# A change to a kernel

A Trainium2 kernel in Tile. Each change is traced through the code before it is run; then its result is given, and at the end why.

## The inputs

From the reference program:

~~~python
D_MODEL = 1024
BATCH = 1
SEQ = 256
DEPTH = 1
CHUNK = 64
Q_BLOCK = 128
EPS = 1e-6
FOX_HEADS = 4
FOX_DIM = 128
GDN_HEADS = 4
GDN_DK = 128
GDN_DV = 128
GDN_CONV = 4
SB_HEADS = 4
SB_DIM = 128
MEM_TOKENS = 256
MEM_HEADS = 4
MEM_DIM = 128
D_FF = 2816
FFN_CONV = 3
N_BRANCH = 3
FOX_W = FOX_HEADS * FOX_DIM
GDN_KW = GDN_HEADS * GDN_DK
GDN_VW = GDN_HEADS * GDN_DV
SB_W = SB_HEADS * SB_DIM
MEM_W = MEM_HEADS * MEM_DIM
IN_SPLITS = (
    FOX_W, FOX_W, FOX_W, FOX_HEADS,
    GDN_KW, GDN_KW, GDN_VW, GDN_HEADS, GDN_HEADS, GDN_VW,
    SB_W, SB_W, SB_W,
    N_BRANCH * D_MODEL,
)
N_IN = sum(IN_SPLITS)
D_MIX = D_MODEL
N_ATTN_HEADS = 8
ATTN_HEAD_DIM = 64
D_ATTN = N_ATTN_HEADS * ATTN_HEAD_DIM
D_POOL = D_MIX - D_ATTN
POOL_WINDOWS = (2, 4, 8, 16)
N_POOL_GROUPS = len(POOL_WINDOWS)
POOL_GROUP_DIM = D_POOL // N_POOL_GROUPS
D_IN = 3 * D_ATTN + D_POOL
MOBA_BLOCK = 256
MOBA_TOPK = 3
Q_CHUNK = 32
N_MEM = 256
XA_HEADS = 4
XA_HEAD_DIM = D_MODEL // XA_HEADS
def setup_inputs(seed=0):
    out = dict(first_inputs(seed))
    for name, value in second_inputs(seed + 1).items():
        if name != "x":
            out[name + "_2"] = value
    return out
def setup_inputs(seed=0):
    import zlib
    import numpy as np
    out = dict(_drawn_inputs(seed))
    spreads = {}
    factors = {'norm_mix': 3.277,
     'fox_qnorm': 8.0,
     'fox_knorm': 8.0,
     'gdn_onorm': 6.936,
     'gate_bias': 8.0,
     'norm_xq': 8.0,
     'norm_mem': 8.0,
     'mq_norm': 8.0,
     'mk_norm': 8.0,
     'norm_ffn': 12.602,
     'ffn_conv_b': 24.774,
     'ffn1_pre_g_2': 64.0,
     'ffn1_post_g_2': 64.0,
     'mix_pre_g_2': 48.081,
     'pool_scale_2': 56.432,
     'mix_post_g_2': 54.945,
     'xa_pre_g_2': 8.0,
     'mem_g_2': 6.633,
     'xa_post_g_2': 63.22,
     'ffn2_pre_g_2': 64.0,
     'ffn2_post_g_2': 64.0}
    for name, (base, spread) in spreads.items():
        noise = np.random.default_rng([zlib.crc32(name.encode()), seed]).standard_normal(out[name].shape)
        drawn = base * np.exp(spread * noise) if base else spread * noise
        out[name] = __import__('jax').numpy.asarray(drawn.astype(out[name].dtype))
    for name, factor in factors.items():
        out[name] = (out[name] * factor).astype(out[name].dtype)
    return out
~~~

## The kernel

This version passes the check below. Parts that the changes do not touch are left out, as marked.

~~~python
import numpy as np
import concourse.bass as bass
import concourse.tile as tile
from concourse import mybir
F32 = mybir.dt.float32
F32R = mybir.dt.float32r
AF = mybir.ActivationFunctionType
ALU = mybir.AluOpType
AX = mybir.AxisListType
PSUM = bass.MemoryType.PSUM
P = 128
T = 256
D = 1024
DFF = 2816
NFF = DFF // P
NEG = -1.0e30
PRINT = True
EST = {}
SPLIT_AHEAD = 4
RAWS = 3
PMM = 3
SPLIT_SURE = 3
LAZY = 0.2
HEADS = 2
LIMIT = {"s2": 6, "pat": 5}
SLACK = 0.15
LN_EXP = "natural_log_exp_and_others"
def columns(entries):
    out, n = {}, 0
    for name, w in entries:
        out[name] = (n, w)
        n += w
    return out, n
VEC, NVEC = columns((
    ("eps1", 1), ("eps128", 1), ("eps4", 1), ("sgn", 1), ("rowbias", 1), ("alog", 1), ("norm_mix", 8),
    ("ones", P),
    ("norm_xq", 8), ("norm_mem", 8), ("norm_ffn", 8),
    ("ffn1_pre_g_2", 8), ("ffn1_post_g_2", 8), ("mix_pre_g_2", 8), ("mix_post_g_2", 8),
    ("xa_pre_g_2", 8), ("mem_g_2", 8), ("xa_post_g_2", 8), ("ffn2_pre_g_2", 8),
    ("ffn2_post_g_2", 8),
    ("gate_bias", 24), ("ffn_conv", 3 * 2 * NFF), ("ffn_conv_b", 2 * NFF), ("gdn_conv", 48),
    ("fox_qnorm", 1), ("fox_knorm", 1), ("mq_norm", 1), ("mk_norm", 1), ("gdn_onorm", 1),
    ("pool_scale_2", 4),
))
NVEC0 = VEC["ones"][0]
CON, NCON = columns((
    ("ident", P), ("rst", T), ("m1l", P), ("u1", P), ("uinc", P),
    ("y2", 64), ("y4", 64), ("y8", 64), ("y16", 64), ("y32", 64),
    ("negtri", P), ("negones", P), ("sb01", P), ("sbneg", 384),
    ("foxm", 384), ("alibi", 384), ("cnt", 4 * 16),
))
def const_tables():
    c = np.zeros((P, NCON), np.float32)
    def put(name, a):
        o, w = CON[name]
        c[:, o:o + w] = np.asarray(a, np.float32).reshape(P, w)
    i = np.arange(P)
    r, q = i[:, None], i[None, :]
    put("ident", r == q)
    rst = np.zeros((P, T))
    rst[0:4] = 1
    rst[64:68] = (np.arange(T) % 64 != 0)[None]
    put("rst", rst)
    put("m1l", (r // 2 == q // 2) & (r == q + 1))
    put("u1", (r // 2 == q // 2) & (q == r + 1))
    for s in (2, 4, 8, 16, 32):
        even = i[(i // s) % 2 == 0][None, :]
# ... lines 68 to 78 left out
    t = np.arange(16)
    put("cnt", np.broadcast_to(np.stack([1.0 / np.minimum(t + 1, w) for w in (2, 4, 8, 16)])
                               .astype(np.float32)[None], (P, 4, 16)))
    return c
class Pace:
    HOP = 0.13
    def __init__(self, nc):
# ... lines 86 to 97 left out
        self.vector = Queue(self, nc.vector, "dve")
        self.gpsimd = Queue(self, nc.gpsimd, "pool")
        self.sync = Queue(self, nc.sync, "dma")
    @staticmethod
    def cells(ap):
        row = ap.ap[0][0]
        lo = ap.offset % row if row else 0
        hi = lo + sum(s * (n - 1) for s, n in list(ap.ap)[1:])
        return ap.tensor.name, lo // 64, hi // 64
    def ready(self, *aps):
        t = 0.0
        for ap in aps:
            n, a, b = self.cells(ap)
            d = self.due.get(n, {})
            t = max([t] + [d.get(i, 0.0) for i in range(a, b + 1)])
        return t
    def issue(self, eng, op, args, kwargs):
        aps = [a for a in list(args) + list(kwargs.values()) if hasattr(a, "tensor")]
        if eng == "dma":
            out = args[0]
            n = 1
# ... lines 119 to 123 left out
        else:
            size = lambda a: int(np.prod([w for _, w in list(a.ap)[1:]]))
            n = max(size(a) for a in aps) if aps else 0
            cols = sum(1 for a in aps[1:] if size(a) == 1 and n > 1)
            start = max(self.free[eng], self.ready(*aps[1:]) + self.HOP if len(aps) > 1 else 0.0)
            if eng == "pe":
                n = size(args[0])
                rate = 1.2 if op == "transpose" else 2.4 if args[1].dtype == F32R else 0.6
                cost = n / rate + 2
                if op == "matmul":
                    cost = max(cost, size(args[1]) / (1.2 if rate > 1 else 0.6) + 1)
                start = max(self.free[eng], self.ready(*(args[1:3] if op == "matmul" else args[1:2])) + self.HOP)
            elif op == "preload_act_table_set":
                cost = 1283
            elif eng == "act":
                cost = 95 + n / 1.2 + 90 * cols
            elif eng == "dve":
                cost = 70 + n / 0.96 + 60 * cols
            else:
                cost = 46 if op == "memset" and n < 64 else 150 + n * 2.1
            if aps:
                start = max(start, self.base.get(args[0].tensor.name, 0.0))
            if eng == "pe":
                cost *= self.clock(start)
            end = start + cost / 1e3
            self.free[eng] = end
            if eng == "pe":
                end += 0.1
        outs = [args[0]] if args and hasattr(args[0], "tensor") else []
# ... lines 153 to 165 left out
    def clock(self, t):
        self.idles = [(a, b) for a, b in self.idles if b > t - 4.0]
        if t - self.free["pe"] > 0.05:
            self.idles.append((self.free["pe"], t))
        idle = sum(b - max(a, t - 4.0) for a, b in self.idles)
        if idle > 2.1:
            self.cold = 2
        elif idle < 0.4:
            self.cold = 1
        return self.cold
    def begin(self, tile, t):
        self.base[tile.tensor.name] = t
        return tile
    def tile(self, key, bufs, t):
        ring = self.rings.setdefault(key, [])
        if len(ring) >= bufs and key[1] in ("wh", "wl", "raw", "pmm", "sq", "rb", "s1", "row"):
            self.base[t.tensor.name] = self.used.get(ring[-bufs], 0.0) + self.HOP
        ring.append(t.tensor.name)
        return t
class Tiles:
    def __init__(self, pace, pool, bufs):
        self.pace, self.pool, self.bufs = pace, pool, bufs
    def tile(self, shape, dt, tag=None, bufs=None, name=None):
        kw = {k: v for k, v in (("tag", tag), ("bufs", bufs)) if v is not None}
        return self.pace.tile((id(self), tag or name), bufs or self.bufs, self.pool.tile(shape, dt, name=name, **kw))
class Queue:
    def __init__(self, pace, engine, name):
        self.pace, self.engine, self.eng = pace, engine, name
    def __getattr__(self, op):
        fn = getattr(self.engine, op)
        def call(*args, **kwargs):
            self.pace.issue(self.eng, op, args, kwargs)
            r = fn(*args, **kwargs)
            if PRINT:
                EST[r.ins.name] = self.pace.span
            return r
        return call
class Job:
    def __init__(self, loads, ncols, act, done, kind="a", need=None, full=None, ready=None, rev=False, late_lo=False):
        self.loads = loads
        self.ncols = ncols
# ... lines 207 to 209 left out
        self.need = need
        self.full = full
        self.ready = ready
        self.ps = None
# ... lines 214 to 217 left out
        k0 = 0
        for name, c, nk in loads:
            for ka in range(0, nk, kper):
                kb = min(nk, ka + kper)
                self.pieces.append({"src": (name, c, ka * ncols, kb * ncols), "k": (k0 + ka, k0 + kb)})
            k0 += nk
        if rev:
            self.pieces.reverse()
class Thread:
    def __init__(self, gen):
        self.gen, self.due = gen, 0.0
class Stream:
    def __init__(self, K):
        self.K = K
        self.pace = K.nc
        self.threads = []
        self.pending = []
        self.ld = self.sp = self.ahead = 0
        self.pcs = []
    def spawn(self, gen):
        th = Thread(gen)
        self.threads.append(th)
        self.advance(th)
        return th
    def advance(self, th):
        self.pace.last = 0.0
        try:
            t = next(th.gen)
        except StopIteration:
            self.threads.remove(th)
            return
        th.due = self.pace.last if t is None else t
    def join(self, *gens):
        ths = [self.spawn(g) for g in gens]
        while any(t in self.threads for t in ths):
            yield
    def step(self):
        self.pace.now = max(self.pace.now, self.pace.free["pe"])
        for th in list(self.threads):
            if th in self.threads and th.due <= self.pace.now + SLACK:
                self.advance(th)
        self.flush()
        if self.sp < self.ahead and max(self.pace.free["act"], self.pace.free["dve"]) <= self.pace.now + LAZY:
            self.split_to(self.sp + 1)
    def flush(self):
        while self.pending:
            j = self.pending[0]
            if j.ready is not None and not (j.ready.v is not None and self.pace.ready(j.ready.v) <= self.pace.now + SLACK):
                break
            self.pending.pop(0)
            j.done(j.ps)
# ... lines 269 to 283 left out
    def set_jobs(self, jobs):
        self.pcs = []
        for g in jobs:
            g = g if isinstance(g, list) else [g]
            for i in range(max(len(j.pieces) for j in g)):
                self.pcs += [(j, j.pieces[i]) for j in g if i < len(j.pieces)]
    def split_to(self, n):
        while self.sp < min(n, len(self.pcs)):
            self.load_to(self.sp + 1)
            self.K.split_weight(self.pcs[self.sp][1])
            self.sp += 1
            if self.ahead:
                self.load_to(self.sp + RAWS)
    def load_to(self, n):
        while self.ld < min(n, len(self.pcs)):
            self.K.load_weight(self.pcs[self.ld][1])
            self.ld += 1
    def run(self):
        begun = []
        for i, (job, pc) in enumerate(self.pcs):
            self.ahead = min(i + SPLIT_AHEAD, len(self.pcs))
            self.split_to(i + SPLIT_SURE)
            for cond, at in ((job.need, job.pieces[0]), (job.full, job.pieces[-1])):
                if cond is not None and pc is at:
                    self.idle(cond)
# ... lines 309 to 323 left out
class Kern:
    def __init__(self, tc, pools, aps):
        self.tc = tc
        self.nc = Pace(tc.nc)
        self.p = {n: Tiles(self.nc, pool, bufs) for n, (pool, bufs) in pools.items()}
        self.w = aps
        self.n = 0
        self.live = {k: [0.0] * m for k, m in LIMIT.items()}
    def nm(self, s):
        self.n += 1
        return f"{s}_{self.n}"
    def V(self, name, j=0):
        o, _ = VEC[name]
        return self.vec[:, o + j:o + j + 1]
    def ones(self):
        o, w = VEC["ones"]
        return self.vec[:, o:o + w]
    def C(self, name):
        o, w = CON[name]
        return self.con[:, o:o + w]
    def a4(self, dt=F32, tag="a4"):
        bufs = {"a4": 12, "g": 12, "sg": 2}[tag]
        return self.p["a"].tile([P, 4, T], dt, tag=tag, bufs=bufs, name=self.nm(tag))
    def g4(self):
        return self.a4(F32, "g")
    def room(self, **n):
        for k, m in n.items():
            while True:
                t = sorted(self.live[k])
                if len(t) >= m and t[m - 1] <= self.nc.now + SLACK:
                    break
                yield t[m - 1] if len(t) >= m else None
    def drop(self, **n):
        for k, m in n.items():
            self.live[k] += [self.nc.last + self.nc.HOP] * m
    def take(self, k):
        t = min(self.live[k])
        self.live[k].remove(t)
        return t
    def s2(self):
        t = self.take("s2")
        return self.nc.begin(self.p["s2"].tile([P, 2, T], F32, tag="s2", name=self.nm("s2")), t)
    def s1(self, tag="s1"):
        w = 16 + T if tag == "row" else T
        return self.p["s1"].tile([P, w], F32, tag=tag, name=self.nm(tag))
    def tiny(self, w):
        return self.p["tiny"].tile([P, w], F32, tag=f"tiny{w}", name=self.nm("tiny"))
    def pmm(self):
        return self.p["pmm"].tile([P, 2, T], F32, tag="pmm", name=self.nm("pmm"))
    def pat(self):
        t = self.take("pat")
        return self.nc.begin(self.p["pat"].tile([P, 512], F32, tag="pat", name=self.nm("pat")), t)
    def mm(self, out, lhsT, rhs, start, stop):
        return self.nc.tensor.matmul(out, lhsT, rhs, start=start, stop=stop, skip_group_check=True)
    def tt(self, out, a, b, op, eng=None):
        (eng or self.nc.vector).tensor_tensor(out, a, b, op=op)
    def table(self, name):
        self.nc.scalar.preload_act_table_set(name)
    def load_weight(self, pc):
        name, c, a, b = pc["src"]
        raw = self.p["raw"].tile([P, 1024], F32, tag="raw", name=self.nm("raw"))
        pc["raw"] = raw[:, :b - a]
        self.nc.sync.dma_start(pc["raw"], self.w[name][c][:, a:b])
    def split_weight(self, pc):
        _, _, a, b = pc["src"]
        m = b - a
        hi = self.p["wh"].tile([P, 1024], F32R, tag="wh", name=self.nm("wh"))[:, :m]
        lo = self.p["wl"].tile([P, 1024], F32R, tag="wl", name=self.nm("wl"))[:, :m]
        self.nc.scalar.activation(hi, pc["raw"], AF.Copy)
        self.nc.vector.tensor_tensor(lo, pc["raw"], hi.bitcast(F32), op=ALU.subtract)
        pc["hl"] = hi, lo
    def products(self, job, pc):
        nt = job.ncols // P if job.kind == "a" else 2
        if job.ps is None:
            job.ps = [self.pmm() for _ in range((nt + 1) // 2)]
        act = job.act()
        hi, lo = pc["hl"]
        ka, kb = pc["k"]
        first, last = pc is job.pieces[0], pc is job.pieces[-1]
        for i in ((0, 1, 2) if job.late_lo else (0, 2, 1)):
            for n in range(nt):
                out = job.ps[n // 2][:, n % 2, :]
                for k in range(ka, kb):
                    xh, xl = act(k)
                    if job.kind == "a":
                        s = (k - ka) * job.ncols + n * P
                        a, b = (lo if i == 1 else hi)[:, s:s + P], (xl if i == 2 else xh)
# ... lines 411 to 417 left out
    def new_act(self, nk, tag="a4"):
        n4 = (nk + 3) // 4
        his = [self.a4(F32R, tag) for _ in range(n4)]
        los = [self.a4(F32R, tag) for _ in range(n4)]
        def act(k):
            return his[k // 4][:, k % 4, :], los[k // 4][:, k % 4, :]
        return act
    def split_hi(self, act, k, src, g=None):
        if g is None:
            self.nc.scalar.activation(act(k)[0], src, AF.Copy)
        else:
            self.nc.scalar.activation(act(k)[0], src, AF.Copy, scale=g)
    def split_lo(self, act, k, src, g=None, eng=None):
        hi, lo = act(k)
        if g is None:
            self.tt(lo, src, hi.bitcast(F32), ALU.subtract, eng)
        else:
            self.nc.vector.scalar_tensor_tensor(lo, src, g, hi.bitcast(F32), op0=ALU.mult, op1=ALU.subtract)
    def split(self, act, k, src, g=None, lo_eng=None):
        self.split_hi(act, k, src, g)
        self.split_lo(act, k, src, g, lo_eng)
    def sq_begin(self):
        return {"acc": None, "left": 4, "adds": 2}
    def sq_add(self, st, src):
        q = self.p["sq"].tile([P, 2, T], F32, tag="sq", name=self.nm("sq"))
# ... lines 443 to 450 left out
        yield
        self.nc.gpsimd.tensor_tensor(st["acc"], st["acc"], q, op=ALU.add)
        st["adds"] -= 1
    def sq_rows(self, st, box, eps="eps1", scale=1.0 / D, urgent=False, col=False):
# ... lines 455 to 459 left out
        else:
            yield nc.ready(st["last"])
            nc.gpsimd.tensor_tensor(st["acc"], st["acc"], st["last"], op=ALU.add)
            one = self.s1()
            nc.gpsimd.tensor_tensor(one, st["acc"][:, 0, :], st["acc"][:, 1, :], op=ALU.add)
            parts = [one]
            yield
        yield from self.room(pat=1)
        ps = self.pat()
# ... lines 469 to 480 left out
        rb = self.p["rb"].tile([P, T + 2], F32, tag="rb", name=self.nm("rb"))
# ... lines 482 to 485 left out
    def headnorm(self, src, dst, g, scale, eps, a=0, b=4):
        nc = self.nc
        js = [slice(i, i + 2) for i in range(a, b, 2)]
        yield from self.room(s2=len(js))
# ... lines 490 to 508 left out
        yield
    def rb2(self, rb, n=2):
        return rb[:, None, 0:T].to_broadcast([P, n, T])
    def softmax_pv(self, src, kind, causal, scale, vs, outs):
# ... lines 513 to 524 left out
        yield from self.room(s2=1)
# ... lines 526 to 536 left out
        yield from self.room(pat=1)
# ... lines 538 to 544 left out
        yield from self.room(s2=1)
# ... lines 546 to 553 left out
        yield from self.room(pat=1)
# ... lines 555 to 562 left out
    def split_c(self, act, k, src):
        self.split_hi(act, k, src)
        yield
        self.split_lo(act, k, src)
        self.drop(pat=1)
def fox_head(K, h, q, k, v, crow, y):
    nc = K.nc
    yield from K.room(pat=1)
    ps = K.pat()
# ... lines 572 to 576 left out
    yield from K.room(s2=1)
    t = K.s2().rearrange("p a b -> p (a b)")[:, :384]
    nc.vector.scalar_tensor_tensor(t, ps[:, :384], P ** -0.5, K.C("foxm"), op0=ALU.mult, op1=ALU.add)
    K.drop(pat=1)
    po = []
    def outs():
        po.append(K.pat())
        return [(po[0][:, :T], 0)]
# ... lines 585 to 589 left out
    yield from K.room(pat=1)
    ps = K.pat()
# ... lines 592 to 595 left out
    yield from K.room(s2=2)
# ... lines 597 to 607 left out
    K.drop(s2=2)
    yield
    yield from K.room(s2=1)
    a = flat(K.s2())
    K.tt(a, z, K.C("sbneg"), ALU.add)
    K.drop(pat=1)
# ... lines 614 to 616 left out
    yield from K.room(pat=1)
# ... lines 618 to 620 left out
    K.drop(s2=1)
    yield
    yield from K.split_c(y, h, po[:, :T])
def mem_head(K, h, q, k, v, y):
    yield from K.room(pat=1)
    ps = K.pat()
    for qb in range(2):
        K.mm(ps[:, qb * T:qb * T + T], q[:, h, qb * P:qb * P + P], k[:, h, :], True, True)
    po = []
    def outs():
        po.append(K.pat())
        return [(po[0][:, :T], 0)]
    yield from K.softmax_pv(ps, "pat", False, P ** -0.5, lambda kb, j: v[:, kb, h * P:h * P + P], outs)
    yield from K.split_c(y, h, po[0][:, :T])
# ... lines 635 to 638 left out
    yield from K.room(pat=1)
    ps = K.pat()
# ... lines 641 to 643 left out
    yield from K.room(s2=1)
    t = K.s2().rearrange("p a b -> p (a b)")[:, :384]
    nc.vector.scalar_tensor_tensor(t, K.C("alibi"), 2.0 ** -(hh + 1), ps[:, :384], op0=ALU.mult, op1=ALU.add)
    K.drop(pat=1)
    def outs():
        if not po:
            po.append(K.pat())
        return [(po[0][hs, :T], 0)]
# ... lines 652 to 654 left out
    yield from K.room(pat=1)
    ps = K.pat()
# ... lines 657 to 661 left out
    def outs():
        po.append(K.pat())
        return [(po[0][:, j * T:j * T + T], j) for j in range(2)]
# ... lines 665 to 670 left out
    K.drop(pat=1)
class Gdn:
    def __init__(self, K):
        self.K = K
        self.gated = False
    def rows(self, ps, rb):
        K, nc = self.K, self.K.nc
        R = slice(0, 68)
# ... lines 679 to 693 left out
        self.cf = K.p["c"].tile([4, T], F32, name="cf")
        nc.vector.tensor_scalar(self.cf, c[0:4], -float(P) ** 0.5, None, op0=ALU.mult)
        tl = K.s1("row")[:, :T]
        G = slice(64, 68)
# ... lines 698 to 703 left out
    def v8(a):
        return a.rearrange("p h (t m) -> p (h t) m", t=2)
    def gates(self):
        K, nc = self.K, self.K.nc
        c, tl, v8 = self.c, self.tl, self.v8
        ident = K.C("ident")
        yield from K.room(pat=1)
# ... lines 711 to 716 left out
        cols = K.p["tiny"].tile([P, 4, 4, 2], F32, tag="cols", bufs=1, name=K.nm("cols"))
        pcv = pc.rearrange("p (a t m) -> p a m t", a=2, t=2)
        lb, gc, be, tail = (cols[:, i] for i in range(4))
# ... lines 720 to 722 left out
        K.drop(pat=1)
        nc.vector.tensor_tensor(be, lb, gc, op=ALU.add)
        yield
        ecol = K.p["tiny"].tile([P, 4, 4, 2], F32, tag="ecol", bufs=1, name=K.nm("ecol"))
# ... lines 727 to 729 left out
        yield from K.room(pat=1)
# ... lines 731 to 736 left out
        self.egl = K.p["tiny"].tile([P, 4, 4], F32, tag="egl", bufs=1, name=K.nm("egl"))
        nc.scalar.activation(self.egl, pg[:, :16].rearrange("p (h n) -> p h n", h=4), AF.Exp)
        K.drop(pat=1)
# ... lines 740 to 774 left out
    def conv(self, ypad, j, tap0, dst):
        K, nc = self.K, self.K.nc
        w = lambda h, i: K.V("gdn_conv", tap0 + h * 4 + i)
        for h in (2 * j, 2 * j + 1):
            nc.scalar.activation(dst[:, h, :], ypad[:, h, 4:260], AF.Copy, scale=w(h, 3))
        yield
        for i in (2, 1, 0):
            for h in (2 * j, 2 * j + 1):
                o = dst[:, h, :]
                nc.vector.scalar_tensor_tensor(o, ypad[:, h, 1 + i:257 + i], w(h, i), o, op0=ALU.mult, op1=ALU.add)
        yield
    def main(self, q, k, v):
        K, nc, v8 = self.K, self.K.nc, self.v8
# ... lines 788 to 834 left out
        for s in (2, 4, 8, 16, 32):
            halves = lambda a: a.rearrange("p i (b two s) -> p i b two s", two=2, s=s)
            flat = lambda a: a.rearrange("p i b s -> p (i b) s")
            Y = K.g4()
# ... lines 839 to 870 left out
        U, WT = K.g4(), K.g4()
# ... lines 872 to 884 left out
        O = K.g4()
        vn = K.g4().rearrange("p h (t m) -> p h t m", t=2)
        U4 = U.rearrange("p h (t m) -> p h t m", t=2)
        S = None
        for n in range(4):
# ... lines 890 to 922 left out
            if n < 3:
# ... lines 924 to 932 left out
                S = Sn
# ... lines 934 to 938 left out
        K.drop(s2=1)
# ... lines 940 to 943 left out
    def __init__(self):
        self.v = None
    def ready(self):
        return self.v is not None
def model(K, aps):
    nc = K.nc
    p = K.p
    st = K.st = Stream(K)
    jobs = []
    x = p["x"].tile([P, 8, T], F32, tag="x", name="x")
    done = set()
    has = lambda *names: (lambda: all(n in done for n in names))
    def job(loads, ncols, act, cb, **kw):
        jobs.append(Job(loads, ncols, act, cb, **kw))
    def weave(n):
        jobs[-n:] = [jobs[-n:]]
    def wait(*names):
        while not all(n in done for n in names):
            yield
    def group(name, n, cb):
        left = [n]
        def f(ps, j):
            cb(ps, j)
            done.add(f"{name}.{j}")
            left[0] -= 1
            if left[0] == 0:
                done.add(name)
        return f
    def mark(gen, name):
        yield from gen
        done.add(name)
    def fm(w, c0, n, act, rb, dst, name, scale=None, **kw):
        def put(ps, j):
            if scale is None:
                K.tt(dst(2 * j), ps[0], K.rb2(rb.v), ALU.mult)
            else:
                for i in range(2):
                    nc.vector.scalar_tensor_tensor(dst(2 * j)[:, i, :], ps[0][:, i, :], scale, rb.v[:, 0:T],
                                                   op0=ALU.mult, op1=ALU.mult)
        g = group(name, n, put)
        def one(j):
            job([(w, c0 + j, 8)], 256, lambda: act.v, lambda ps: g(ps, j), ready=rb, **kw)
        return one
    def tm(w, c0, n, act, rb, dst, name, **kw):
        def put(ps, j):
            for t in range(2):
                nc.scalar.activation(dst(j)[:, t, :], ps[0][:, t, :], AF.Copy, scale=rb.v[:, T + t:T + t + 1])
        g = group(name, n, put)
        def one(j):
            job([(w, c0 + j, 8)], 256, lambda: act.v, lambda ps: g(ps, j), kind="b", ready=rb, **kw)
        return one
    class Lazy:
        def __init__(self, make):
            self.make, self.t = make, None
        def __call__(self):
            if self.t is None:
                self.t = self.make()
            return self.t
    def pair_of(*lz):
        return lambda n: lz[n // 4]()[:, n % 4:n % 4 + 2, :]
    def tm_of(lz):
        return lambda j: lz().rearrange("p (t a) b -> p t (a b)", t=2)[:, :, 256 * j:256 * j + 256]
    def residual(loads_of, n, act, gain, need=None, full=None, col=False):
        nact, rb, sq = Box(), Box(), K.sq_begin()
        box = Box()
        left = [n]
        def part(q, m):
# ... lines 1011 to 1023 left out
            yield from K.sq_add(sq, xs)
        def cb(ps, j):
            if j == 0:
                K.table(LN_EXP)
                st.spawn(K.sq_rows(sq, rb, col=col))
            st.spawn(part(ps[0], 2 * j))
        for j in range(n):
            job(loads_of(j), 256, lambda: act.v, lambda ps, j=j: cb(ps, j), need=need, full=full)
        return nact, rb
    def post(loads_of, act, post_g, half, next_gain, need=None, full=None, col=False, rev=False, weave_n=0):
        nact, rb, sq = Box(), Box(), K.sq_begin()
        f = [Lazy(lambda: K.a4(tag="sg")) for _ in range(2)]
        fs = lambda n: f[n // 2]()[:, 2 * (n % 2):2 * (n % 2) + 2, :]
        xs = lambda n: x[:, 2 * n:2 * n + 2, :]
        left = [4]
        def chain():
            r, sq2 = Box(), K.sq_begin()
            yield from K.sq_rows(sq, r, "eps4" if half else "eps1", (4.0 if half else 1.0) / D, urgent=True)
            a = K.new_act(8) if next_gain else None
            if next_gain:
                st.spawn(K.sq_rows(sq2, rb, col=col))
            yield nc.ready(r.v)
            for n in (2, 3):
                K.tt(fs(n), fs(n), K.rb2(r.v), ALU.mult, nc.gpsimd)
            K.tt(fs(0), fs(0), K.rb2(r.v), ALU.mult)
            def finish(n):
                for i in range(2):
                    K.split_hi(a, 2 * n + i, x[:, 2 * n + i, :], K.V(next_gain, 2 * n + i))
                yield
                for i in range(2):
                    K.split_lo(a, 2 * n + i, x[:, 2 * n + i, :], K.V(next_gain, 2 * n + i))
                left[0] -= 1
                if left[0] == 0:
                    nact.v = a
                yield from K.sq_add(sq2, xs(n))
            left[0] = 4
            for n in range(4):
                K.tt(xs(n), xs(n), fs(n), ALU.add)
                if n == 0:
                    K.tt(fs(1), fs(1), K.rb2(r.v), ALU.mult)
                yield nc.ready(xs(n))
                if next_gain:
                    st.spawn(finish(n))
                else:
                    nc.sync.dma_start(aps["out"][:, 2 * n:2 * n + 2, :], xs(n))
        def part(q, n):
            for i in range(2):
                m = 2 * n + i
                nc.scalar.activation(f[m // 4]()[:, m % 4, :], q[:, i, :], AF.Copy, scale=K.V(post_g, m))
            yield from K.sq_add(sq, q)
        def cb(ps, n):
            if n == 0:
                K.table(LN_EXP)
            if left[0] == 1:
                st.spawn(K.sq_add(sq, ps[0]))
                for i in range(2):
                    m = 2 * n + i
                    nc.scalar.activation(f[m // 4]()[:, m % 4, :], ps[0][:, i, :], AF.Copy, scale=K.V(post_g, m))
                st.spawn(chain())
            else:
                st.spawn(part(ps[0], n))
            left[0] -= 1
        for n in range(4):
            job(loads_of(n), 256, lambda: act.v, lambda ps, n=n: cb(ps, n), need=need, full=full, rev=rev)
            if n + 1 == weave_n:
                weave(weave_n)
        return nact, rb
    def down_loads(w):
        return lambda n: [(w, 3 * n + i, nk) for i, nk in enumerate((8, 8, 6))]
# ... lines 1093 to 1099 left out
    def start_part(js):
        for j in js:
            for i in range(2):
                K.split(x0, 2 * j + i, x[:, 2 * j + i, :], K.V("norm_mix", 2 * j + i))
    G = Gdn(K)
# ... lines 1105 to 1107 left out
        def th():
            yield
            yield from G.conv(K.ypad, j, 16 * i, (gq, gk, gv)[i]())
            if i == 2 and j == 1:
                K.table("silu_and_others")
                for lz in (gk, gq, gv):
                    for b in range(2):
                        nc.scalar.activation(lz()[:, 2 * b:2 * b + 2, :], lz()[:, 2 * b:2 * b + 2, :], AF.Silu)
                K.table(LN_EXP)
                done.add("silu")
                st.spawn(mark(G.main(gq(), gk(), gv()), "gdn"))
        st.spawn(th())
    def small_in(ps):
        def th():
            yield from G.rows(ps[0], xrb.v)
            yield from G.gates()
        st.spawn(th())
    sq_, sk_, sv_ = (Lazy(K.a4) for _ in range(3))
    yc, ya, yb = Box(), Box(), Box()
    def make(box, n, tag="a4"):
        if box.v is None:
            box.v = K.new_act(n, tag)
        return box.v
    def tok(lz):
        return lz().rearrange("p (t a) b -> p t (a b)", t=2)
    job([("w_small", 0, 8)], 128, lambda: xact.v, small_in, ready=xrb)
    jq = fm("w_in", 8, 2, xact, xrb, pair_of(sq_), "sq", scale=P ** -0.5)
    jk = fm("w_in", 10, 2, xact, xrb, pair_of(sk_), "sk")
    jv = tm("w_in", 12, 2, xact, xrb, tm_of(sv_), "sv")
    def jg(i, j):
        job([("w_in", 2 * i + j, 8)], 256, lambda: xact.v, lambda ps: gdn_in(ps, i, j), ready=xrb)
# ... lines 1139 to 1150 left out
    def stick_pair(j):
        yield from wait(f"sv.{j}", "silu")
        y = make(yc, 4)
        for h in (2 * j, 2 * j + 1):
            yield from turn(stick_head(K, h, sq_(), sk_(), tok(sv_), y))
            done.add(f"stick{h}")
    heads = [0]
    def turn(gen):
        while heads[0] >= HEADS:
            yield
        heads[0] += 1
        yield from gen
        heads[0] -= 1
    sgb = {}
    def gates(b):
        sg = [Lazy(lambda: K.a4(tag="sg")) for _ in range(2)]
        sgb[b] = sg
        left = [4]
        dst = pair_of(*sg)
        def cb(ps, j):
            K.tt(dst(2 * j), ps[0], K.rb2(xrb.v), ALU.mult)
            left[0] -= 1
            if left[0] == 0:
                done.add(f"raw{b}")
        for j in range(4):
            job([("w_in", 20 + 4 * b + j, 8)], 256, lambda: xact.v, lambda ps, j=j: cb(ps, j))
# ... lines 1177 to 1223 left out
    jq = fm("w_in", 14, 2, xact, xrb, pair_of(fq), "fq")
    jk = fm("w_in", 16, 2, xact, xrb, pair_of(fk), "fk")
    jv = tm("w_in", 18, 2, xact, xrb, tm_of(fv), "fv")
# ... lines 1227 to 1238 left out
    def fox_pair(j):
        yield from wait(f"fq.{j}", f"fk.{j}")
        yield nc.ready(fq()[:, 2 * j:2 * j + 2, :], fk()[:, 2 * j:2 * j + 2, :])
        yield from st.join(*(K.headnorm(t(), t(), K.V(g), 1.0 / P, "eps1", 2 * j, 2 * j + 2)
                             for t, g in ((fq, "fox_qnorm"), (fk, "fox_knorm"))))
        yield from wait(f"fv.{j}")
        y = make(ya, 4)
        for h in (2 * j, 2 * j + 1):
            yield from turn(fox_head(K, h, fq(), fk(), tok(fv), G.cf, y))
            done.add(f"fox{h}")
    def yb_out():
        yield from wait("gdn", "gzs")
        O = G.O
        yb.v = K.new_act(4, "g")
        yield nc.ready(O, gz())
        for h in range(0, 4, 2):
            K.tt(O[:, h:h + 2, :], O[:, h:h + 2, :], gz()[:, h:h + 2, :], ALU.mult)
        for h in range(4):
            yield nc.ready(O[:, h, :])
            K.split_hi(yb.v, h, O[:, h, :])
        for h in range(4):
            yield nc.ready(yb.v(h)[0])
            K.split_lo(yb.v, h, O[:, h, :])
        done.add("yb")
    def load_mem(name, gain, tag):
        act, rb = Box(), Box()
        def th():
            a = K.new_act(8, tag)
            s = K.sq_begin()
            st.spawn(K.sq_rows(s, rb, col=True))
            for j in range(4):
                yield from K.room(s2=1)
# ... lines 1271 to 1273 left out
                for i in range(2):
                    K.split_hi(a, 2 * j + i, src[:, i, :], K.V(gain, 2 * j + i))
                yield
                for i in range(2):
                    K.split_lo(a, 2 * j + i, src[:, i, :], K.V(gain, 2 * j + i))
                yield from K.sq_add(s, src)
                K.drop(s2=1)
# ... lines 1281 to 1285 left out
    def mem_k(n0, n, **kw):
        fm("w_mkv", n0, n, m1act, m1rb, lambda t: mk()[:, 2 * n0 + t:2 * n0 + t + 2, :], f"mk{n0}",
           need=m1act.ready, **kw)(0)
    xk = [Lazy(K.a4) for _ in range(2)]
    xv = [Lazy(K.a4) for _ in range(2)]
    def xa_kv(c):
        if c < 4:
            d = pair_of(*xk)
            fm("xa_wkv_2", c, 1, m2act, m2rb, lambda t: d(2 * c), f"xkv{c}", need=m2act.ready)(0)
        else:
            d = tm_of(xv[(c - 4) // 2])
            tm("xa_wkv_2", c, 1, m2act, m2rb, lambda j: d(c % 2), f"xkv{c}", need=m2act.ready)(0)
    mem_k(0, 1)
    mem_k(1, 1)
    mix("w_ob", yb, 1, ("yb",), False, True)
    act, rb = residual(lambda j: [("w_out", j, 8)], 4, mact, "norm_xq", need=has("mixed"))
    xa_kv(0)
    jq = fm("w_mq", 0, 2, act, rb, pair_of(mq), "mq", need=act.ready)
    jv = tm("w_mkv", 2, 2, m1act, m1rb, tm_of(mv), "mv")
    ym = Box()
    def mk_norm():
        yield from wait("mk0", "mk1")
        yield nc.ready(mk())
        yield from K.headnorm(mk(), mk(), K.V("mk_norm"), 1.0 / P, "eps1")
    def mem_pair(j):
        yield from wait(f"mq.{j}")
        yield nc.ready(mq()[:, 2 * j:2 * j + 2, :])
        yield from K.headnorm(mq(), mq(), K.V("mq_norm"), 1.0 / P, "eps1", 2 * j, 2 * j + 2)
        yield from wait("mkn", f"mv.{j}")
        y = make(ym, 4)
        def head(h):
            yield from turn(mem_head(K, h, mq(), mk(), tok(mv), y))
            done.add(f"mem{h}")
        yield nc.ready(mq()[:, 2 * j:2 * j + 2, :], mk())
        for h in (2 * j, 2 * j + 1):
            st.spawn(head(h))
    jq(0)
    jv(0)
    jq(1)
    jv(1)
    xa_kv(1)
    xa_kv(2)
    act, rb = residual(lambda j: [("w_mo", j, 4)], 4, ym, "norm_ffn", need=has("mem0", "mem1"), full=has("mem2", "mem3"))
    xa_kv(3)
    def ffn(w, act, rb, unit, name):
        h = Box()
        def cb(ps, j):
            if h.v is None:
                K.table("silu_and_others")
                h.v = K.new_act(NFF, "g")
            st.spawn(mark(unit(ps[0], j, h.v, rb.v), f"{name}{j}"))
        for j in range(NFF):
            job([(w, j, 8)], 256, lambda: act.v, lambda ps, j=j: cb(ps, j), need=act.ready, ready=rb)
        return h
    def conv_unit(ps, j, h, r):
        yp = K.ypad[:, 2 * (j % 2):2 * (j % 2) + 2, :]
        K.tt(yp[:, :, 4:260], ps, K.rb2(r), ALU.mult)
        yield
        yield from K.room(s2=1)
        u = K.s2()
        w = lambda i, k: K.V("ffn_conv", (i * NFF + j) * 3 + k)
        for i in range(2):
            nc.scalar.activation(u[:, i, :], yp[:, i, 4:260], AF.Identity, scale=w(i, 2),
                                 bias=K.V("ffn_conv_b", i * NFF + j))
        yield
        for k in (1, 0):
            for i in range(2):
                nc.vector.scalar_tensor_tensor(u[:, i, :], yp[:, i, 2 + k:258 + k], w(i, k), u[:, i, :],
                                               op0=ALU.mult, op1=ALU.add)
        yield
        yield from gate_unit(u, j, h)
    def swiglu_unit(ps, j, h, r):
        u = K.s2()
        K.tt(u, ps, K.rb2(r), ALU.mult)
        yield
        yield from gate_unit(u, j, h)
    def gate_unit(u, j, h):
        nc.scalar.activation(u[:, 0, :], u[:, 0, :], AF.Silu)
        yield
        nc.gpsimd.tensor_tensor(u[:, 0, :], u[:, 0, :], u[:, 1, :], op=ALU.mult)
        yield
        K.split_hi(h, j, u[:, 0, :])
        yield
        K.split_lo(h, j, u[:, 0, :], eng=nc.gpsimd)
        K.drop(s2=1)
    h = ffn("w_up", act, rb, conv_unit, "up")
    act, rb = residual(down_loads("w_down"), 4, h, "ffn1_pre_g_2", need=has("up17"), full=has("up21"))
    xa_kv(4)
    h = ffn("ffn1_w_up_2", act, rb, swiglu_unit, "up1")
    act, rb = post(down_loads("ffn1_w_down_2"), h, "ffn1_post_g_2", True, "mix_pre_g_2",
                   need=has("up117"), full=has("up121"), col=True)
    xa_kv(5)
    xa_kv(6)
    q2, k2, v2 = (Lazy(K.g4) for _ in range(3))
    yact = Box()
    jq = fm("w_in_2", 0, 2, act, rb, pair_of(q2), "q2", scale=0.125, need=act.ready)
    jk = fm("w_in_2", 2, 2, act, rb, pair_of(k2), "k2")
    jv = tm("w_in_2", 4, 2, act, rb, tm_of(v2), "v2")
    pool_left = [4]
    for j in range(2):
        jq(j)
        jk(j)
        jv(j)
    def moba(hh, po, ended):
        yield from wait(f"q2.{hh // 4}", f"k2.{hh // 4}", f"v2.{hh // 4}")
        j = hh // 4
        yield nc.ready(q2()[:, 2 * j:2 * j + 2, :], k2()[:, 2 * j:2 * j + 2, :])
        y = make(yact, 8, "g")
        yield from turn(moba_head(K, hh, q2(), k2(), tok(v2), po, ended))
        if len(ended) == 2:
            yield from K.split_c(y, hh // 2, po[0][:, :T])
            done.add(f"moba{hh // 2}")
    def pool_unit(p0, g, r):
        w = 2 << g
        row = lambda: K.s1("row")
        cur = row()
        nc.gpsimd.memset(cur[:, 0:16], 0.0)
        K.tt(cur[:, 16:], p0, r[:, 0:T], ALU.mult)
        yield
        pin = K.s1()
        nc.scalar.activation(pin, cur[:, 16:], AF.Copy)
        d = 1
        while d < w:
            nxt = row()
            nc.gpsimd.memset(nxt[:, 0:16], 0.0)
            nc.gpsimd.tensor_tensor(nxt[:, 16:], cur[:, 16:], cur[:, 16 - d:16 + T - d], op=ALU.add)
            cur = nxt
            d *= 2
        yield
        cnt = K.C("cnt").rearrange("p (g t) -> p g t", g=4)[:, g, :]
        dd = row()
        nc.vector.tensor_tensor(dd[:, 0:16], cur[:, 16:32], cnt, op=ALU.mult)
        nc.vector.tensor_scalar(dd[:, 16:T], cur[:, 32:], 1.0 / w, None, op0=ALU.mult)
        yield
        nc.gpsimd.tensor_tensor(pin, dd[:, 0:T], pin, op=ALU.subtract)
        yield
        yield from K.room(pat=1)
        pp = K.pat()
        K.mm(pp[:, :T], K.poolw[:, g, :], pin, True, True)
        yield
        y = row()[:, :T]
        nc.scalar.activation(y, pp[:, :T], AF.Copy, scale=K.V("pool_scale_2", g))
        K.drop(pat=1)
        a = make(yact, 8, "g")
        K.split_hi(a, 4 + g, y)
        yield
        K.split_lo(a, 4 + g, y)
        pool_left[0] -= 1
        if pool_left[0] == 0:
            done.add("pool")
    def pool_cb(ps, j):
        def both():
            for i in range(2):
                yield from pool_unit(ps[0][:, i, :], 2 * j + i, rb2.v)
        st.spawn(both())
    rb2 = rb
    for j in range(2):
        job([("w_in_2", 6 + j, 8)], 256, (lambda a: lambda: a.v)(act), lambda ps, j=j: pool_cb(ps, j))
    act, rb = post(lambda n: [("w_out_2", n, 8)], yact, "mix_post_g_2", False, "xa_pre_g_2",
                   need=has("pool"), full=has("moba0", "moba1", "moba2", "moba3"), rev=True, weave_n=3)
    xa_kv(7)
    xq = [Lazy(K.g4) for _ in range(2)]
    yx = Box()
    jq = fm("xa_wq_2", 0, 4, act, rb, pair_of(*xq), "xq", need=act.ready)
    for j in range(4):
        jq(j)
    def xa(hh):
        yield from wait(f"xq.{hh}")
        y = make(yx, 8, "g")
        tq = lambda m: xq[m // 4]()[:, m % 4, :]
        tk = lambda m: xk[m // 4]()[:, m % 4, :]
        tv = lambda hh: tok(xv[hh // 2])[:, :, 256 * (hh % 2):256 * (hh % 2) + 256]
        yield nc.ready(tq(2 * hh), tq(2 * hh + 1))
        yield from turn(xa_head(K, hh, tq, tk, tv, y))
        done.add(f"xa.{hh}")
    act, rb = post(lambda n: [("xa_wo_2", n, 8)], yx, "xa_post_g_2", False, "ffn2_pre_g_2",
                   need=has("xa.0", "xa.1"), full=has("xa.2", "xa.3"), weave_n=3)
    h = ffn("ffn2_w_up_2", act, rb, swiglu_unit, "up2")
    post(down_loads("ffn2_w_down_2"), h, "ffn2_post_g_2", True, None, need=has("up217"), full=has("up221"))
    def after(names, gen):
        yield from wait(*names)
        yield from gen()
    pos = [[] for _ in range(4)]
    ends = [[] for _ in range(4)]
    st.threads += [Thread(g) for g in (
        stick_pair(0), stick_pair(1), sigmoids(2, "stick0", "stick1", "stick2", "stick3"),
        fox_pair(0), fox_pair(1), sigmoids(0, "fox0", "fox1", "fox2", "fox3"), yb_out(), sigmoids(1),
        after(["mixw_oa"], m1load), after(["raw1"], m2load), mark(mk_norm(), "mkn"), mem_pair(0), mem_pair(1),
        *(moba(hh, pos[hh // 2], ends[hh // 2]) for hh in range(8)), *(xa(hh) for hh in range(4)),
    )]
    st.set_jobs(jobs)
    st.load_to(1)
    start_part((0,))
    st.split_to(1)
    start_part((1,))
    for j in range(2, 4):
        nc.sync.dma_start(x[:, 2 * j:2 * j + 2, :], aps["xT"][:, 2 * j:2 * j + 2, :])
    st.load_to(2)
    nc.sync.dma_start(K.vec[:, NVEC0:], aps["vec"][:, NVEC0:])
    start_part((2, 3))
    st.split_to(2)
    for j in range(4):
        st.spawn(K.sq_add(xsq, x[:, 2 * j:2 * j + 2, :]))
    st.load_to(3)
    nc.sync.dma_start(K.con, aps["con"])
    nc.sync.dma_start(K.poolw, aps["pool_w"])
    st.spawn(K.sq_rows(xsq, xrb, col=True))
    st.run()
def build(tc, aps):
    from contextlib import ExitStack
    nc = tc.nc
    with ExitStack() as es:
        pool = lambda name, bufs, **kw: es.enter_context(tc.tile_pool(name=name, bufs=bufs, **kw))
        bufs = {"x": 1, "c": 1, "a": 12, "s2": 6, "s1": 3, "tiny": 8, "sq": 4, "rb": 4, "wh": 4, "wl": 4, "raw": 3,
                "pmm": 3, "pat": 5}
        pools = {n: (pool(n, b, **({"space": PSUM} if n in ("pmm", "pat") else {})), b) for n, b in bufs.items()}
        K = Kern(tc, pools, aps)
        c = K.p["c"]
        K.vec = c.tile([P, NVEC], F32, name="vec")
        K.con = c.tile([P, NCON], F32, name="con")
        K.poolw = c.tile([P, 4, P], F32, name="poolw")
        K.ypad = c.tile([P, 4, 260], F32, name="ypad")
        with tc.manual_schedule():
            nc.gpsimd.memset(K.ypad[:, :, 0:4], 0.0)
            model(K, aps)
            if PRINT: print('EST', K.nc.free)
def pack(w, tiles, ncols, ksplit=None):
# ... lines 1513 to 1527 left out
def layout(inp):
    a = {k: np.asarray(v) for k, v in inp.items()}
    out = {}
    def fm(v):
        return np.ascontiguousarray(v[0].T.reshape(8, P, T).transpose(1, 0, 2))
    out["xT"], out["memT"], out["memT_2"] = fm(a["x"]), fm(a["mem"]), fm(a["mem_2"])
    vec = np.zeros((P, NVEC), np.float32)
    def put(name, v):
        o, w = VEC[name]
        vec[:, o:o + w] = v
# ... lines 1538 to 1566 left out
    for name in ("w_oa", "w_ob", "w_oc", "w_mo"):
        out[name] = pack(a[name][0], list(range(8)), 256)
    for name in ("w_out", "w_mq", "w_mkv", "w_in_2", "w_out_2", "xa_wq_2", "xa_wkv_2", "xa_wo_2"):
        out[name] = pack(a[name][0], list(range(a[name].shape[2] // P)), 256)
    inter = [t for j in range(NFF) for t in (j, NFF + j)]
# ... lines 1572 to 1578 left out
def kernel(**inputs):
# ... lines 1580 to 1584 left out
    for name, a in arrays.items():
        aps[name] = nc.dram_tensor(name, a.shape, mybir.dt.from_np(a.dtype), kind="ExternalInput").ap()
    aps["out"] = nc.dram_tensor("out_0_dram", (P, 8, T), F32, kind="ExternalOutput").ap()
# ... lines 1588 to 1593 left out
~~~

## The check

Each version is built for the chip and then run in the instruction-level simulator with its race detector on. The run must end, and the outputs must be finite and agree with the reference within bounds. A version can fail by a data race, a semaphore race, a deadlock, NaN or inf, wrong values, a read of memory that it has not written, or a refusal by the build. The simulator fills memory that was never written with NaN and refuses most reads of bytes that still belong to an earlier tile. Tile gives a tile its slot at its first write; tiles of one tag take their slots in the order in which the code first writes them, while other ready work may be reordered; a deadlock over slots is found when the kernel is built.

## Change 1, to the kernel above

~~~diff
--- before.py
+++ after.py
@@ -22,6 +22,7 @@
 SPLIT_SURE = 3
 LAZY = 0.2
 HEADS = 2
+MOBA_ORDER = "q0 k0 v0 q1 k1 v1 p0 p1"
 LIMIT = {"s2": 6, "pat": 5}
 SLACK = 0.15
 LN_EXP = "natural_log_exp_and_others"
@@ -1379,13 +1380,9 @@
     q2, k2, v2 = (Lazy(K.g4) for _ in range(3))
     yact = Box()
     jq = fm("w_in_2", 0, 2, act, rb, pair_of(q2), "q2", scale=0.125, need=act.ready)
-    jk = fm("w_in_2", 2, 2, act, rb, pair_of(k2), "k2")
-    jv = tm("w_in_2", 4, 2, act, rb, tm_of(v2), "v2")
+    jk = fm("w_in_2", 2, 2, act, rb, pair_of(k2), "k2", need=act.ready)
+    jv = tm("w_in_2", 4, 2, act, rb, tm_of(v2), "v2", need=act.ready)
     pool_left = [4]
-    for j in range(2):
-        jq(j)
-        jk(j)
-        jv(j)
     def moba(hh, po, ended):
         yield from wait(f"q2.{hh // 4}", f"k2.{hh // 4}", f"v2.{hh // 4}")
         j = hh // 4
@@ -1397,50 +1394,47 @@
             done.add(f"moba{hh // 2}")
     def pool_unit(p0, g, r):
         w = 2 << g
-        row = lambda: K.s1("row")
-        cur = row()
-        nc.gpsimd.memset(cur[:, 0:16], 0.0)
-        K.tt(cur[:, 16:], p0, r[:, 0:T], ALU.mult)
+        eng = nc.vector if g > 1 else nc.gpsimd
+        a, b = K.s1("row"), K.s1("row")
+        for t in (a, b):
+            nc.gpsimd.memset(t[:, 0:16], 0.0)
+        K.tt(a[:, 16:], p0, r[:, 0:T], ALU.mult)
         yield
         pin = K.s1()
-        nc.scalar.activation(pin, cur[:, 16:], AF.Copy)
+        nc.scalar.activation(pin, a[:, 16:], AF.Copy)
+        yield nc.ready(a)
         d = 1
         while d < w:
-            nxt = row()
-            nc.gpsimd.memset(nxt[:, 0:16], 0.0)
-            nc.gpsimd.tensor_tensor(nxt[:, 16:], cur[:, 16:], cur[:, 16 - d:16 + T - d], op=ALU.add)
-            cur = nxt
+            eng.tensor_tensor(b[:, 16:], a[:, 16:], a[:, 16 - d:16 + T - d], op=ALU.add)
+            a, b = b, a
             d *= 2
         yield
         cnt = K.C("cnt").rearrange("p (g t) -> p g t", g=4)[:, g, :]
-        dd = row()
-        nc.vector.tensor_tensor(dd[:, 0:16], cur[:, 16:32], cnt, op=ALU.mult)
-        nc.vector.tensor_scalar(dd[:, 16:T], cur[:, 32:], 1.0 / w, None, op0=ALU.mult)
-        yield
-        nc.gpsimd.tensor_tensor(pin, dd[:, 0:T], pin, op=ALU.subtract)
+        nc.vector.tensor_tensor(b[:, 0:16], a[:, 16:32], cnt, op=ALU.mult)
+        nc.vector.tensor_scalar(b[:, 16:T], a[:, 32:], 1.0 / w, None, op0=ALU.mult)
+        nc.vector.tensor_tensor(pin, b[:, 0:T], pin, op=ALU.subtract)
         yield
         yield from K.room(pat=1)
         pp = K.pat()
         K.mm(pp[:, :T], K.poolw[:, g, :], pin, True, True)
         yield
-        y = row()[:, :T]
+        y = a[:, :T]
         nc.scalar.activation(y, pp[:, :T], AF.Copy, scale=K.V("pool_scale_2", g))
         K.drop(pat=1)
-        a = make(yact, 8, "g")
-        K.split_hi(a, 4 + g, y)
-        yield
-        K.split_lo(a, 4 + g, y)
+        act = make(yact, 8, "g")
+        K.split_hi(act, 4 + g, y)
+        yield
+        K.split_lo(act, 4 + g, y)
         pool_left[0] -= 1
         if pool_left[0] == 0:
             done.add("pool")
-    def pool_cb(ps, j):
-        def both():
+    def jp(j, rb=rb):
+        def cb(ps, j):
             for i in range(2):
-                yield from pool_unit(ps[0][:, i, :], 2 * j + i, rb2.v)
-        st.spawn(both())
-    rb2 = rb
-    for j in range(2):
-        job([("w_in_2", 6 + j, 8)], 256, (lambda a: lambda: a.v)(act), lambda ps, j=j: pool_cb(ps, j))
+                st.spawn(pool_unit(ps[0][:, i, :], 2 * j + i, rb.v))
+        job([("w_in_2", 6 + j, 8)], 256, (lambda a: lambda: a.v)(act), lambda ps: cb(ps, j), need=act.ready, ready=rb)
+    for c in MOBA_ORDER.split():
+        {"q": jq, "k": jk, "v": jv, "p": jp, "x": xa_kv}[c[0]](int(c[1]))
     act, rb = post(lambda n: [("w_out_2", n, 8)], yact, "mix_post_g_2", False, "xa_pre_g_2",
                    need=has("pool"), full=has("moba0", "moba1", "moba2", "moba3"), rev=True, weave_n=3)
     xa_kv(7)
~~~

### Trace

1. Diff, hunk by hunk.
 - `MOBA_ORDER`: new string of eight job codes.
 - `jk`, `jv`: gain `need=act.ready`. The `for j in range(2)` emission loop goes and is replaced by the loop over `MOBA_ORDER.split()`.
 - `pool_unit` start: two "row" tiles `a, b` taken together, both memset on gpsimd; `eng` is gpsimd for g = 0, 1 and vector for g = 2, 3.
 - Add loop: ping-pong between `a` and `b` instead of a fresh row per trip.
 - Tail: `dd` becomes `b`, `y` becomes `a`, the subtraction moves from gpsimd to vector, local `a` is renamed `act`.
 - `pool_cb`/`both` becomes `jp`/`cb`: the two units of a job are spawned separately; `ready=rb` and `need=act.ready` are added.

2. Job order and names. "q0 k0 v0 q1 k1 v1 p0 p1" calls jq(0), jk(0), jv(0), jq(1), jk(1), jv(1), jp(0), jp(1). The removed loop gave the same six, followed by the two pool jobs. "x" is in the table but not in the string. `fm` and `tm` take `act` as a parameter. `jp` binds `rb=rb` at its definition and `(lambda a: lambda: a.v)(act)` at its call, both before `act, rb = post(...)` rebinds them. `cb` passes `rb.v` to `pool_unit`, and `ready=rb` makes `flush` hold the job until `j.ready.v is not None`. The names close.

3. Does `need` bring a hang? `act.ready` is true once `nact.v = a` is set in `finish`. jq already carried it as the first job, so the later ones find it true. Closed.

4. Arithmetic of the ping-pong. A row is 16 + 256 = 272 wide. For g = 3, w = 16, d = 1, 2, 4, 8. Trip one writes b[:,16:] from a[:,16:] and a[:,15:271]; swap; the middle trips write the other tile; the last reads from 16-8 = 8 to 264. Columns 0..15 of both tiles are zeroed by `for t in (a, b)` and not overwritten during the loop, so padding is zero on every trip. For g = 0 there is one trip, d = 1. Each add writes one tile and reads the other, so input and output do not overlap.

5. Tail. After the last swap the sum is in `a`. b[:,0:16] takes a[:,16:32] times cnt; b[:,16:256] takes a[:,32:272], 240 columns each. `pin = b[:,0:T] - pin` is vector on SBUF with fp32 operands, in place at the same addresses. `y = a[:,:T]` is written after the reads of `a`, and Tile tracks the WAR. Width 256 of 272 fits. Values agree with the old form.

6. `yield nc.ready(a)`: `cells` uses `ap.ap`, `ap.offset`, `ap.tensor`; `nc.ready(O, gz())` and `nc.ready(mk())` pass whole tiles likewise. The old code had no yield there. Fine.

7. PSUM. Each unit takes one pat after `room(pat=1)` and drops it after the activation; `room` yields until a slot is live, and nothing runs between its break and `K.pat()`. pmm: both halves of `ps[0]` are now read in the first advance of each unit, earlier than before. Closed.

8. Slots of tag "row". `s1()` calls `self.p["s1"].tile([P, w], F32, tag=tag, ...)` without `bufs`, and `build` gives `"s1": 3`. So there are three row slots. How many rows are live at once? Trip through `cb` for j = 0:
 - `st.spawn(pool_unit(..., g=0))` advances at once to its first yield. It emits gpsimd memset a0 (slot 0), gpsimd memset b0 (slot 1), vector multiply into a0.
 - `st.spawn(pool_unit(..., g=1))` follows in the same callback, with no yield between. It emits gpsimd memset a1 (slot 2), then gpsimd memset b1, a fourth row. It needs the slot of a0.

9. When does a0 free? Its last accessor is `K.split_lo(act, 4 + g, y)` or, by swap parity, the equivalent: for w = 2 one swap makes the variable `a` the tile b0, so y lies in b0. Tile a0 is then the variable `b`, whose last read is `nc.vector.tensor_tensor(pin, b[:, 0:T], pin, ...)`. That comes after `eng.tensor_tensor(b[:, 16:], a[:, 16:], ...)` of unit 0, and for g = 0 `eng` is `nc.gpsimd`.

10. So the chain is: the memset of b1 waits for the release of a0; the release waits for vector reads of unit 0; these wait for unit 0's gpsimd add; that add is written after the memset of b1 on the same gpsimd queue. The Trainium skill's PSUM page states that the GpSimdE queue is strict FIFO, so an add queued behind a waiting memset does not start. That is a cycle.

11. Can the add be put ahead of the memset? That needs the scheduler to move it. The body is under `with tc.manual_schedule():`, and the code around it is built to keep the written order: `room` yields until the drop of an s2 or pat slot has been emitted, before another is taken. That care would be pointless if blocked first writes were simply overtaken. "row" has no such guard; `Pace.tile` only records an estimate in `base`. If ready work may still pass the blocked memset, the cycle dissolves. The printed lines favour the written order without settling it fully.

12. Did the removed form avoid this? `both()` ran `yield from pool_unit` for i = 0 and then i = 1. Within a unit each fourth row followed the emitted last reads of the row three back: for g = 0, cur, nxt, dd, y, with cur's reads (activation and add) all written before y. The sequencing removed here was what kept releases ahead of reuses.

13. Job j = 1, briefly: units 2 and 3 add on vector, so a memset of b3 blocked on gpsimd would not by itself stop unit 2's vector adds, though `cb` again asks for four rows at once. Written order with slot release still places the request before the releasing instructions. Tag "s1" holds one pin per unit, and at most three are free of waits with units from both jobs live. Secondary.

14. Omitted parts: `idle`, `run`, `issue`, `sq_rows`, `moba_head` are partly or wholly out of view. None of them can insert a release between the two spawns, which are adjacent in `cb`.

15. Weighing. Values, names, widths and zero padding close. The first fault met is the fourth row tile in `cb` for j = 0, taken with three slots while its release lies behind it on gpsimd. The forecast is a deadlock over slots found at the build, with a remaining chance of passing if the builder reorders ready gpsimd work past the blocked memset.

Verdict before the run: it deadlocks (chance of passing: 24 in 100).

### Result

The version deadlocked.

~~~text
DeadlockException: Deadlock detected!
Tile row_1358_10036 (needed by I-10038, InstMemset from kernel.py::199) is waiting for a slot of tag 'row' of pool 's1' (bufs=3); all of that tag's slots are held by row_1355_10030, row_1356_10031, row_1357_10035.
Tile raw_1387_10174 (needed by I-10175, InstDMACopy from kernel.py::199) is waiting for a slot of tag 'raw' of pool 'raw' (bufs=3); all of that tag's slots are held by raw_1354_9998, raw_1361_10044, raw_1372_10097.
If the tiles on a line above must be live at the same time, raise bufs= for their tag or give some of them another tag.
  line 1582, in kernel: with tile.TileContext(nc) as tc:
~~~

## Trying a fix

Steps 8 to 10 found it: row_1358_10036, needed by I-10038, is b1; the holders row_1355, row_1356 and row_1357 are a0, b0 and a1, with bufs=3. The raw line likely follows. A guard must count rows, across both jobs too; LIMIT with room does so without more SBUF.

~~~diff
--- before.py
+++ after.py
@@ -24,5 +24,5 @@
 HEADS = 2
 MOBA_ORDER = "q0 k0 v0 q1 k1 v1 p0 p1"
-LIMIT = {"s2": 6, "pat": 5}
+LIMIT = {"s2": 6, "pat": 5, "row": 3}
 SLACK = 0.15
 LN_EXP = "natural_log_exp_and_others"
@@ -1396,4 +1396,7 @@
         w = 2 << g
         eng = nc.vector if g > 1 else nc.gpsimd
+        yield from K.room(row=2)
+        for _ in range(2):
+            K.take("row")
         a, b = K.s1("row"), K.s1("row")
         for t in (a, b):
@@ -1426,4 +1429,5 @@
         yield
         K.split_lo(act, 4 + g, y)
+        K.drop(row=2)
         pool_left[0] -= 1
         if pool_left[0] == 0:
~~~

A unit now takes its two rows only after the previous unit has emitted its last use of both, so each reused slot has its release earlier in the written order. Waiting units keep their halves of two pmm tiles longer, but p0 and p1 are followed by jobs that need "pool", so no third request should block. Hidden lines could still hold rows or bring another slot fault; passing is likely. Chance of passing: 85 in 100.

The patched version passed the check.

The run confirms that no slot deadlock is left for the check; the patched version was not run on a chip. The patch cures the fault but orders more than needed: two rows of three per unit make all four pool units run in turn, giving up the overlap that the separate spawns sought. The ping-pong stays. Dropping the row in `b` after the subtraction could return some overlap; no run tried it.

## Why change 1 failed

The message states the deciding rule: a tag has `bufs` slots, and each live tile holds one. When no slot of its tag is free, a tile's first write waits until one is released, so under `tc.manual_schedule()`, as here, that release must not depend on work queued behind that write. Before the change, `both()` ran the units of one job in turn, and each unit took its rows one by one, each after the reads of all its older rows but the latest had been written.

On a chip. The build stops while the instructions are being ordered, so no program exists and nothing reaches a chip.

The trace in hindsight. The forecast was right, by the right cause; steps 8 to 10 decide it.

Step 9 corrects its own opening: after one swap the first tile is `b`, last read by the subtraction.

Step 11's doubt, whether ready work could pass the blocked memset, is settled: the build found no such way out. Step 13's side worry about "s1" pins has little room in the patched version, which keeps three slots there, runs the pool units in turn and passed. Steps 8 and 9 rest on printed lines; step 3 rests also on `idle`, which is left out, and the builder's ordering was open, as step 11 marked.

To carry over. When a change runs two generators side by side that used to run in turn, add up the tiles that both first write before either reaches the reads that release them, and compare the sum with the `bufs` of that tag. A sum above `bufs` deadlocks where every release that the waiting write could use depends on work that cannot start before that write.
